# A change to a kernel

A Trainium2 kernel in Tile for eight cores. Each change is traced through the code before it is run; then its result is given, and at the end why.

## The inputs

From the reference program:

~~~python
D_MODEL = 1024
BATCH = 1
SEQ = 512
DEPTH = 2
MLA_HEADS = 8
MLA_Q_LORA = 256
MLA_KV_LORA = 128
MLA_NOPE = 64
MLA_ROPE = 32
MLA_V = 64
MLA_WIDTH = MLA_HEADS * MLA_V
DIFF_HEADS = 4
DIFF_HEAD_DIM = 64
DIFF_WIDTH = DIFF_HEADS * 2 * DIFF_HEAD_DIM
DIFF_ROT = DIFF_HEAD_DIM // 4
ROPE_THETA = 500000.0
Q_BLOCK = 128
DEEPNORM_ALPHA = (2 * DEPTH) ** 0.25
DEEPNORM_BETA = (8 * DEPTH) ** -0.25
LN_EPS = 1e-5
RMS_EPS = 1e-6
IN_SPLITS = (MLA_Q_LORA, MLA_KV_LORA, MLA_ROPE, MLA_WIDTH,
             DIFF_WIDTH, DIFF_WIDTH, DIFF_WIDTH, DIFF_WIDTH, 2 * D_MODEL)
IN_COLS = sum(IN_SPLITS)
kernel_name = "hybrid_mla_diffattn_gated_deepnorm"
_drawn_inputs = setup_float32
def setup_float32(seed: int = 0) -> dict:
    key = jax.random.key(0)
    ks = jax.random.split(key, 16)
    f32 = jnp.float32
    def nrm(k, shape, scale):
        return jax.random.normal(k, shape, f32) * scale
    return {
        "x": jax.random.normal(ks[0], (BATCH, SEQ, D_MODEL), f32),
        "w_in": nrm(ks[1], (DEPTH, D_MODEL, IN_COLS), D_MODEL ** -0.5),
        "g_q": 1.0 + nrm(ks[2], (DEPTH, MLA_Q_LORA), 0.02),
        "w_q_up": nrm(ks[3], (DEPTH, MLA_Q_LORA, MLA_HEADS * (MLA_NOPE + MLA_ROPE)), MLA_Q_LORA ** -0.5),
        "g_kv": 1.0 + nrm(ks[4], (DEPTH, MLA_KV_LORA), 0.02),
        "w_kv_up": nrm(ks[5], (DEPTH, MLA_KV_LORA, MLA_HEADS * (MLA_NOPE + MLA_V)), MLA_KV_LORA ** -0.5),
        "diff_lambda": nrm(ks[6], (DEPTH, 4, DIFF_HEAD_DIM), 0.1),
        "g_diff": 1.0 + nrm(ks[7], (DEPTH, 2 * DIFF_HEAD_DIM), 0.02),
        "w_branch_a": nrm(ks[8], (DEPTH, MLA_WIDTH, D_MODEL), MLA_WIDTH ** -0.5),
        "w_branch_b": nrm(ks[9], (DEPTH, DIFF_WIDTH, D_MODEL), DIFF_WIDTH ** -0.5),
        "b_merge": nrm(ks[10], (DEPTH, 2 * D_MODEL), 0.02),
        "w_out": nrm(ks[11], (DEPTH, D_MODEL, D_MODEL), D_MODEL ** -0.5 * DEEPNORM_BETA),
        "ln_gamma": 1.0 + nrm(ks[12], (DEPTH, D_MODEL), 0.02),
        "ln_beta": nrm(ks[13], (DEPTH, D_MODEL), 0.02),
    }
def setup_float32(seed=0):
    import zlib
    import numpy as np
    out = dict(_drawn_inputs(seed))
    spreads = {}
    factors = {'g_q': 8.0,
     'w_q_up': 3.677,
     'g_kv': 8.0,
     'w_kv_up': 3.32,
     'diff_lambda': 3.052,
     'g_diff': 8.0,
     'w_branch_a': 3.306,
     'b_merge': 8.0}
    for name, (base, spread) in spreads.items():
        noise = np.random.default_rng([zlib.crc32(name.encode()), seed]).standard_normal(out[name].shape)
        drawn = base * np.exp(spread * noise) if base else spread * noise
        out[name] = __import__('jax').numpy.asarray(drawn.astype(out[name].dtype))
    for name, factor in factors.items():
        out[name] = (out[name] * factor).astype(out[name].dtype)
    return out
def setup_inputs():
    return {k: jnp.asarray(v).astype(jnp.bfloat16) for k, v in setup_float32(0).items()}
~~~

## The kernel

This version passes the check below. Parts that the changes do not touch are left out, as marked.

~~~python
import math
import numpy as np
from concourse import mybir
import concourse.bass as bass
from concourse.replica_groups import PhysicalAddress, get_dma_mask_from_physical, logical_to_physical_core_id
BF = mybir.dt.bfloat16
HF = mybir.dt.float16
F32 = mybir.dt.float32
AF = mybir.ActivationFunctionType
ALU = mybir.AluOpType
AX = mybir.AxisListType
ROPE_THETA = 500000.0
# ... lines 13 to 51 left out
    by = {o[0]: o for o in ops}
# ... lines 53 to 97 left out
def kernel(tc, ins, outs):
# ... lines 99 to 111 left out
    with tc.sbuf_pool(name="const", bufs=1) as cp, \
# ... lines 113 to 120 left out
            return ps_s.tile([128, 512], F32, name="pS", tag="s")
        def pA():
            return ps_a.tile([128, 512], F32, name="pA", tag="a")
        def pT(dt=HF):
            return ps_t.tile([128, 1024], dt, name="pT", tag="t")
        held = []
        hold = [False]
        gate = [None]
        def ld(out, in_):
# ... lines 130 to 133 left out
            if gate[0] is not None:
                tc.add_manual_dep(i.ins, gate[0].ins.name, mybir.DependencyInfo(mybir.DependencyClass.Sync, mybir.DependencyReason.DATA), reason="load order")
# ... lines 136 to 142 left out
        def load_mla(l):
            w = wp.tile([128, 2, 96], BF, name=f"wqraw{l}")
            ld(out=w[:], in_=ins["w_q_up"][l, :, :].rearrange("(k p) c -> p k c", p=128))
            wkv = wp.tile([128, 128], BF, name=f"wkv{l}")
# ... lines 147 to 149 left out
        def prep_mla(l, after=None):
            w, wq = mraw[l][0], wqs[l]
# ... lines 152 to 166 left out
        def load_gates(l):
            wg = wp.tile([128, 8, 256], BF, name="wg", tag="wg")
            for j in range(2):
                ld(out=wg[:, 4 * j:4 * j + 4, :], in_=w_in[l, j * 512:(j + 1) * 512, bass.ds(pid * 256 + 2976, 256)].rearrange("(k p) c -> p k c", p=128))
            return wg
# ... lines 172 to 192 left out
        gqk = cp.tile([128, 2, 256], BF, name="gqk")
        for t in range(4):
# ... lines 195 to 197 left out
            if t == 2:
                ld(out=gqk[0:64, :, :].rearrange("p l c -> p (l c)"), in_=ins["g_q"][:, :].rearrange("l c -> (l c)").partition_broadcast(64))
        ld(out=gqk[64:128, :, 0:128], in_=ins["g_kv"][:, :].rearrange("l c -> (l c)").partition_broadcast(64).rearrange("p (l c) -> p l c", l=2))
        hmat = cp.tile([128, 4, 128], HF, name="hmat")
        ld(out=hmat[:], in_=hm_d[:, :, :])
        idh, perm = hmat[:, 0, :], hmat[:, 1, :]
# ... lines 204 to 223 left out
        wg = load_gates(0)
        mraw.append(load_mla(1))
        wba, wbb = load_branches(0)
        pmat = cp.tile([128, 2, 128], HF, name="pmat")
# ... lines 228 to 233 left out
        def release(after):
            gate[0] = after
            for o, i in held:
                ld(out=o, in_=i)
            gate[0] = None
        negh = cp.tile([128, 2], F32, name="negh")
        nc.gpsimd.memset(negh[:], -0.5)
        ybs = [cp.tile([128, 8, 64], HF, name=f"ybs{l}") for l in range(2)]
        for l in range(2):
            nc.gpsimd.memset(ybs[l][:], 0.0)
        yhl = [cp.tile([128, 2, 64], HF, name=f"yhl{t}") for t in range(4)]
# ... lines 245 to 251 left out
        def warm(T, n, w=512):
            for _ in range(n):
                nc.tensor.matmul(T[:, 0:w], lhsT=wz[:, 0:128], rhs=wz[:, 0:w], start=True, stop=True)
# ... lines 255 to 261 left out
        C = pA()
        C2 = pA()
        warm(C, 10, 256)
        nc.vector.memset(C[0:64, 256:257], 16e-3)
# ... lines 266 to 271 left out
        def x_tr(T, t):
            for k in range(8):
                nc.tensor.transpose(T[:, k * 128:(k + 1) * 128], xall[:, t, k * 128:(k + 1) * 128], idb[:])
        def x_ev(T, t):
            iv = T[:].rearrange("p (k f) -> p k f", k=8)
            (nc.scalar.copy if t in (1, 3) else nc.vector.tensor_copy)(out=xT[:, :, t * 128:(t + 1) * 128], in_=iv)
        def xt_tile():
            return ps_s.tile([128, 1024], BF, name="xt", tag="s")
        warm(C, 3, 256)
        xt0 = xt_tile()
        x_tr(xt0, 0)
        x_ev(xt0, 0)
        warm(C, 1, 256)
        def c_mm(lhs, wc, KO, i0, n):
            i = i0
            for k in range(8):
                for h in range(2):
                    nc.tensor.matmul((C, C2)[h][h * 64:(h + 1) * 64, 0:256], lhsT=lhs(k), rhs=wc[:, KO[k], h * 256:(h + 1) * 256], start=i == 0, stop=i == n - 1)
                i += 1
        colls, blocks, arrive = {}, {}, []
        def enter(key, outs_, n):
            blocks[key] = tc.collective(replica_groups=G8, shared_outs=[o[:] for o in outs_], sems=n, stream=key)
            colls[key] = blocks[key].__enter__()
        def close(key):
            blocks[key].__exit__(None, None, None)
        def a2a(dst, src, i):
            cc = colls["y"]
            inc = cc.remote_dma_broadcast_einops(dst, src, remote_sem=cc.sems[i], rearrange="R P S F -> S P R F")
            arrive.append((i, inc, dst))
        KT = [(k % 2) * 4 + k // 2 for k in range(8)]
        KO = list(range(8))
        c_mm(lambda k: xTo0[:, k, :], wc, KT, 0, 8)
        bmh = cp.tile([128, 2, 2], F32, name="bmh")
        cl = cp.tile([128, 256], F32, name="cl")
        nc.vector.memset(cl[64:128, 128:192], 0.0)
# ... lines 307 to 318 left out
        late, khi = {}, []
# ... lines 320 to 324 left out
        def late_loads(after):
            gate[0] = after
            late["wba"], late["wbb"] = load_branches(1)
            late["wo"] = load_out(1)
            gate[0] = None
        for l in range(2):
            last = l == 1
            nv = 1 if last else 2
            junk = sp.tile([128, 384], BF, name="junk")
            junkd = sp.tile([128, 129], BF, name="junkd")
            wq_d, wk_d, wv_d, wgb = wd
            wkv = mraw[l][1]
            def X(k, a=0, n=512):
                return xT[:, k, a:a + n] if l == 0 else xT[k // 4][:, k % 4, a:a + n]
            def xq(k, a=0, n=256):
                return (xT[:, k, :] if l == 0 else xT[k // 4][:, k % 4, :])[:, bass.ds(par_t * 256 + a, n)]
            ops = []
            def op(name, eng, dur, deps, fn, rel=0.0, alloc=None, uses=(), lat=0.0):
                ops.append((name, eng, dur, tuple(deps), fn, rel, alloc, tuple(uses), lat))
            PS = {}
# ... lines 345 to 351 stand in the diff
            qkr = sp.tile([128, 768], HF, name="qkr")
            ds = [sp.tile([128, 2], F32, name=f"ds{u}") for u in range(2)]
            rs = [sp.tile([128, 1], F32, name=f"rs{t}") for t in range(4)]
            rr = [sp.tile([128, 1], F32, name=f"rr{t}") for t in range(4)]
            gts = [sp.tile([128, 8, 64], GD, name=f"gts{l}{j}") for j in range(2)]
            gtg = [sp.tile([128, 8, 64], GD, name=f"gtg{l}{j}") for j in range(2)]
            o2 = [sp.tile([128, 128], F32, name=f"o2{u}") for u in range(2)]
            dr = [sp.tile([128, 2], F32, name=f"dr{u}") for u in range(2)]
            obm = [sp.tile([128, 1], F32, name=f"obm{u}") for u in range(2)]
            obr = [sp.tile([128, 1], F32, name=f"obr{u}") for u in range(2)]
            yb = [sp.tile([128, 128], HF, name=f"yb{u}") for u in range(2)]
            gsab = sp.tile([128, 512], F32, name="gsab")
            th = sp.tile([128, 512], F32, name="th")
            VD = sp.tile([128, 4, 128], HF, name="VD")
            V = sp.tile([128, 2, 256], HF, name="V")
            kh = sp.tile([128, 512], HF, name="kh")
            qh = sp.tile([128, 512], HF, name="qh")
            kl = sp.tile([128, 512], HF, name="kl")
            qf = sp.tile([128, 512], F32, name="qf")
            ql = sp.tile([128, 512], HF, name="ql")
# ... lines 372 to 378 stand in the diff
            rstd = sp.tile([128, 1], F32, name="rstd")
# ... lines 380 to 449 stand in the diff
            op("kc", "D", 0.35, ["kde"], lambda: nc.vector.tensor_mul(out=qkc[:, 256:768], in0=qk[:, 256:768], in1=cs[:, 0, :]))
            op("qc", "D", 0.2, ["qde"], lambda: nc.vector.tensor_mul(out=qkc[:, 0:256], in0=qk[:, 0:256], in1=cs[:, 0, qs]))
            op("ks", "D", 0.6, ["rk"], lambda: nc.vector.tensor_mul(out=qks[:, 256:768], in0=PS["RK"][:], in1=cs[:, 1, :]), uses=["RK"])
            op("qs", "D", 0.35, ["rq"], lambda: nc.vector.tensor_mul(out=qks[:, 0:256], in0=PS["RQ"][:, 0:256], in1=cs[:, 1, qs]), uses=["RQ"])
            op("ka", "D", 0.35, ["ks", "kc"], lambda: nc.vector.tensor_add(out=qkr[:, 256:768], in0=qkc[:, 256:768], in1=qks[:, 256:768]))
            op("qa", "D", 0.2, ["qs", "qc"], lambda: nc.vector.tensor_add(out=qkr[:, 0:256], in0=qkc[:, 0:256], in1=qks[:, 0:256]))
            for t in range(4):
                def f(t=t):
                    for k in range(8):
                        vd_last[0] = mm_(PS["VD"][:, t * 128:(t + 1) * 128], lhsT=X(k, t * 128, 128), rhs=wv_d[:, KO[k], :], start=k == 0, stop=k == 7)
                    if l == 1 and t == 2:
                        late_loads(vd_last[0])
                op(f"vd{t}", "P", 0.53, [f"vd{t - 1}"] if t else ["kdb"], f, rel=R["vd"], alloc=("a", "VD") if t == 0 else None, uses=["VD"])
            op("vde", "A", 0.5, ["vd3"], lambda: nc.scalar.copy(out=VD[:], in_=PS["VD"][:].rearrange("p (t v) -> p t v", t=4)), uses=["VD"])
            for t in range(4):
                def f(t=t):
                    for k in range(8):
                        mm_(PS["G"][:, t * 64:(t + 1) * 64], lhsT=X(k, t * 128, 128), rhs=wga[:, KO[k], :], start=k == 0, stop=k == 7)
                op(f"ga{t}", "P", 0.3, [f"ga{t - 1}"] if t else ["vd0"], f, rel=R["ga"], alloc=("a", "G") if t == 0 else None, uses=["G"])
            for u in range(2):
                def f(u=u):
                    for k in range(8):
                        mm_(PS["G"][:, 256 + u * 128:256 + (u + 1) * 128], lhsT=xq(k, u * 128, 128), rhs=wgb[:, KO[k], :], start=k == 0, stop=k == 7)
                op(f"gb{u}", "P", 0.53, ["ga3" if u == 0 else "gb0"], f, rel=R["gb"], uses=["G"])
            op("gth", "A", 0.5, ["gb1"], lambda: nc.scalar.activation(out=th[:], in_=PS["G"][:], func=AF.Tanh, scale=0.5), uses=["G"])
            op("gs", "D", 0.6, ["gth"], lambda: nc.vector.scalar_tensor_tensor(out=gsab[:], in0=th[:], scalar=1.0, in1=PS["G"][:], op0=ALU.add, op1=ALU.mult), uses=["G"])
            gsb = sp.tile([128, 256], F32, name="gsb")
            def f():
                for u in range(2):
                    nc.gpsimd.tensor_mul(out=gsb[:, u * 128:(u + 1) * 128], in0=gsab[:, 256 + u * 128:256 + (u + 1) * 128], in1=gds[:, l, :])
            op("gsb", "G", 0.85, ["gs"] + (["lam1"] if l == 0 else []), f)
            def soft_ops(n, sdep, rs_ap, out_key, ev):
                st_ = {}
                def f1():
                    st_["nm"] = pp.tile([128, 1], F32, name="nm", tag="nm")
                    nc.vector.reduce_max(st_["nm"][:], PS[n][:], axis=AX.X, negate=True)
                def f2():
                    st_["P"] = pp.tile([128, 512], HF, name="P", tag="P")
                    nc.scalar.activation(out=st_["P"][:], in_=PS[n][:], func=AF.Exp, bias=st_["nm"][:], accum_out=rs_ap)
                def f3():
                    for k in range(4):
                        nc.tensor.transpose(PS["T" + n][:, k * 128:(k + 1) * 128], st_["P"][:, k * 128:(k + 1) * 128], idh)
                def f4():
                    st_["PT"] = pp.tile([128, 4, 128], HF, name="PT", tag="PT")
                    iv = PS["T" + n][:, 0:512].rearrange("p (k f) -> p k f", k=4)
                    if ev == "A":
                        nc.scalar.copy(out=st_["PT"][:], in_=iv)
                    else:
                        nc.vector.tensor_copy(out=st_["PT"][:], in_=iv)
                op("x" + n, "D", 0.6, [sdep], f1, uses=[n])
                op("e" + n, "A", 0.67, ["x" + n], f2, uses=[n])
                op("t" + n, "P", 0.26, ["e" + n], f3, alloc=("t", "T" + n), uses=["T" + n])
                op(out_key, ev, 0.5 if ev == "A" else 0.35, ["t" + n], f4, uses=["T" + n])
                return st_
            sdst = []
            for u in range(2):
                for m in range(2):
                    n = f"S{u}{m}"
                    def f(u=u, m=m, n=n):
                        ml_ = slice(m * 64, (m + 1) * 64)
                        mm_(PS[n][:], lhsT=qkr[ml_, u * 128:(u + 1) * 128], rhs=qkr[ml_, 256:768], start=True, stop=True)
                    op("m" + n, "P", PM, ["ka", "qa"] + (["mS00"] if n != "S00" else []), f, alloc=("s", n), uses=[n])
                    st_ = soft_ops(n, "m" + n, ds[u][:, m:m + 1], "p" + n, "D")
                    def f(u=u, m=m, st_=st_):
                        o = u * 256 + m * 128
                        for k in range(4):
# ... lines 516 to 538 stand in the diff
                sdeps = ["qh", "kh", "khr"]
            else:
                op("qf", "D", 0.6, ["q"], lambda: nc.vector.tensor_mul(out=qf[:], in0=PS["Q"][:], in1=tm[:]), uses=["Q"])
# ... lines 542 to 548 stand in the diff
                nc.scalar.copy(out=V[:, 0, :], in_=PS["VO"][:, 0:256])
            op("vh", "A", 0.27, ["v"], f, uses=["VO"])
            if not last:
                op("vl", "D", 0.35, ["vh"], lambda: nc.vector.tensor_sub(out=V[:, 1, :], in0=PS["VO"][:, 0:256], in1=V[:, 0, :]), uses=["VO"])
            for t in range(4):
                n = f"M{t}"
                def f(t=t, n=n):
                    sl = slice(t * 128, (t + 1) * 128)
                    mm_(PS[n][:], lhsT=qh[:, sl], rhs=kh[:], start=True, stop=last)
                    if not last:
                        mm_(PS[n][:], lhsT=qh[:, sl], rhs=kl[:], start=False, stop=False)
                        mm_(PS[n][:], lhsT=ql[:, sl], rhs=kh[:], start=False, stop=True)
                op("m" + n, "P", PM if last else 3 * PM, sdeps + (["v"] if t == 3 else []), f, alloc=("s", n), uses=[n])
                st_ = soft_ops(n, "m" + n, rs[t][:], "p" + n, "A" if t == 3 else "D")
                def f(t=t, st_=st_):
                    i = 0
                    for k in range(4):
                        for s in range(nv):
                            mm_(PS[f"O{t % 2}"][:, t * 64:(t + 1) * 64], lhsT=st_["PT"][:, k, :], rhs=V[:, s, k * 64:(k + 1) * 64], start=i == 0, stop=i == 4 * nv - 1)
                            i += 1
                op("v" + n, "P", 0.13 * nv, ["p" + n, "vh" if last else "vl"] + ([f"y{t - 2}"] if t > 1 else []), f, alloc=("s", f"O{t}") if t < 2 else None, uses=[f"O{t % 2}"])
                def f(t=t):
                    Ot = PS[f"O{t % 2}"][:, t * 64:(t + 1) * 64]
                    nc.vector.scalar_tensor_tensor(out=yhl[t][:, bass.ds(par_v, 1), :].rearrange("p o v -> p (o v)"), in0=Ot, scalar=rr[t][:], in1=gsab[:, t * 64:(t + 1) * 64], op0=ALU.mult, op1=ALU.mult)
                op(f"r{n}", "D", 0.08, ["e" + n], lambda t=t: nc.vector.reciprocal(rr[t][:], rs[t][:]))
                op(f"y{t}", "D", 0.2, ["v" + n, "gs", f"r{n}"], f, uses=[f"O{t % 2}"])
            for h in range(2):
                def f(h=h):
                    for t in (2 * h, 2 * h + 1):
                        nc.tensor.transpose(PS[f"ya{h}"][0:YP, (t % 2) * 128:(t % 2 + 1) * 128], yhl[t][:].rearrange("p o v -> p (o v)"), idh)
                op(f"yt{h}", "P", 0.14, ["y0", "y1", "pM3"] if h == 0 else ["y2", "y3", "yt0"], f, alloc=("t", f"ya{h}"), uses=[f"ya{h}"])
            op("ye0", "A", 0.27, ["yt0"], lambda: nc.scalar.copy(out=yas[:, 0:4, :], in_=PS["ya0"][0:YP, 0:256].rearrange("p (s f) -> p s f", s=4)), uses=["ya0"])
            def f():
                nc.vector.tensor_copy(out=yas[:, 4:8, :], in_=PS["ya1"][0:YP, 0:256].rearrange("p (s f) -> p s f", s=4))
                a2a(yag[:], yas[:], 0)
            op("ye1", "D", 0.2, ["yt1", "ye0"], f, uses=["ya1"], lat=5.0)
            for u in range(2):
                def f(u=u):
                    nc.vector.reciprocal(dr[u][:], ds[u][:])
                    nc.vector.tensor_scalar_mul(out=dr[u][:, 1:2], in0=dr[u][:, 1:2], scalar1=nlam[:, l:l + 1])
                op(f"dr{u}", "D", 0.25, [f"eS{u}0", f"eS{u}1", "lam"], f)
                op(f"o2{u}", "A", 0.26, [f"dr{u}", f"vS{u}1"], lambda u=u: nc.scalar.activation(out=o2[u][:], in_=PS[f"OD{u}"][:, u * 256 + 128:u * 256 + 256], func=AF.Copy, scale=dr[u][:, 1:2]), uses=[f"OD{u}"])
                op(f"ob{u}", "D", 0.27, [f"o2{u}"], lambda u=u: nc.vector.scalar_tensor_tensor(out=ob[u][:, 0:128], in0=PS[f"OD{u}"][:, u * 256:u * 256 + 128], scalar=dr[u][:, 0:1], in1=o2[u][:], op0=ALU.mult, op1=ALU.add), uses=[f"OD{u}"])
                op(f"oq{u}", "A", 0.3, [f"ob{u}"], lambda u=u: nc.scalar.activation(out=junk[:, 0:129], in_=ob[u][:], func=AF.Square, scale=1.0 / math.sqrt(128.0), accum_out=obm[u][:]))
                def f(u=u):
                    nc.gpsimd.tensor_tensor(out=obr[u][:], in0=obm[u][:], in1=negh[:, 0:1], op=ALU.pow)
                op(f"or{u}", "G", 0.55, [f"oq{u}"], f)
                op(f"yb{u}", "D", 0.27, [f"or{u}", "gsb"], lambda u=u: nc.vector.scalar_tensor_tensor(out=yb[u][:], in0=ob[u][:, 0:128], scalar=obr[u][:], in1=gsb[:, u * 128:(u + 1) * 128], op0=ALU.mult, op1=ALU.mult))
            def f():
                for u in range(2):
                    nc.tensor.transpose(PS["yb"][:, u * 128:(u + 1) * 128], yb[u][:], idh)
            op("ybt", "P", 0.14, ["yb0", "yb1"], f, alloc=("t", "yb"), uses=["yb"])
            def f():
                ye = nc.scalar.copy(out=ybs[l][:, bass.ds(par_s * 4, 4), :], in_=PS["yb"][:, 0:256].rearrange("p (s f) -> p s f", s=4))
                a2a(ybg[:], ybs[l][:], 1)
                if l == 1:
                    gate[0] = ye
                    load_ln(1)
                    gate[0] = None
            op("ybe", "A", 0.3, ["ybt"], f, uses=["yb"], lat=4.0)
            for j in range(2):
                for q_ in range(8):
                    def f(j=j, q_=q_):
                        for k in (q_,):
                            mm_(PS[f"GM{j}"][:], lhsT=(late["wg"] if last else wg)[:, KO[k], j * 128:(j + 1) * 128], rhs=X(k), start=k == 0, stop=k == 7)
                    prev = [f"gm{j}{q_ - 1}"] if q_ else (["yt1", "gm07"] if j else ["k"])
                    op(f"gm{j}{q_}", "P", PM, prev, f, rel=R["gm"], alloc=("s", f"GM{j}") if q_ == 0 else None, uses=[f"GM{j}"])
                def f(j=j):
                    nc.scalar.activation(out=gts[j][:], in_=PS[f"GM{j}"][:].rearrange("p (s f) -> p s f", s=8), func=AF.Tanh, scale=0.5, bias=bmh[:, l, j:j + 1])
                    a2a(gtg[j][:], gts[j][:], 2 + j)
                op(f"gt{j}", "A", 0.57, [f"gm{j}7"] + (["lam1"] if l == 0 else []), f, uses=[f"GM{j}"], lat=0.0 if j == 0 else 2.0)
            wq = wqs[l]
            if l == 0:
                op("wqp", "G", 0.7, ["crs"], lambda: prep_mla(0, pw[0]), rel=4.5)
                def f():
                    for i in range(2):
                        m_ = nc.gpsimd.tensor_mul(out=lpr[:, i], in0=dlv[:, i, :, 0, :], in1=dlv[:, i, :, 1, :])
                        tc.add_manual_dep(m_.ins, khi[0].ins.name, mybir.DependencyInfo(mybir.DependencyClass.NoSync, mybir.DependencyReason.SCHED_ONLY), reason="order")
                op("lam0", "G", 0.8, ["klr"], f, rel=17.0)
                def f():
                    m_ = nc.gpsimd.tensor_scalar_mul(out=bmh[:], in0=bmr[:], scalar1=0.5)
                    tc.add_manual_dep(m_.ins, khi[0].ins.name, mybir.DependencyInfo(mybir.DependencyClass.NoSync, mybir.DependencyReason.SCHED_ONLY), reason="order")
                    prep_mla(1, khi[0])
                    for i in range(2):
                        m_ = nc.gpsimd.tensor_scalar_mul(out=gds[:, i, :], in0=gdr[:, i, :], scalar1=1.0 - lam_init[i])
                        tc.add_manual_dep(m_.ins, khi[0].ins.name, mybir.DependencyInfo(mybir.DependencyClass.NoSync, mybir.DependencyReason.SCHED_ONLY), reason="order")
                op("lam1", "G", 2.0, ["lam0"], f)
                def f():
                    nc.vector.reduce_sum(lsum[:], lpr[:].rearrange("p l a d -> p (l a) d"), axis=AX.X)
                    nc.scalar.activation(out=lexp[:], in_=lsum[:], func=AF.Exp)
                    for i in range(2):
                        nc.vector.tensor_sub(out=nlam[:, i:i + 1], in0=lexp[:, 2 * i + 1:2 * i + 2], in1=lexp[:, 2 * i:2 * i + 1])
                        nc.vector.tensor_scalar_add(out=nlam[:, i:i + 1], in0=nlam[:, i:i + 1], scalar1=-lam_init[i])
                op("lam", "D", 1.0, ["lam0"], f)
# ... lines 643 to 649 stand in the diff
            arrive.clear()
            close("y")
            if last:
                enter("o", og, 2)
            else:
                xT = [cp.tile([128, 4, 512], HF, name=f"xT1{b}") for b in range(2)]
                enter("x", xT, 2)
            if l == 1:
                wba, wbb, wo = late["wba"], late["wbb"], late["wo"]
            SPLIT = 384
            OUT = [pA(), pA()]
            cols = [slice(0, SPLIT), slice(SPLIT, 512)]
            wid = [SPLIT, 512 - SPLIT]
            for b in range(2):
                o_ = OUT[b][:, 0:wid[b]]
                if l == 0:
                    nc.tensor.matmul(o_, lhsT=pmat[:, 0, :], rhs=xo[:, cols[b]], start=True, stop=False)
# ... lines 667 to 673 left out
            mh = [sp.tile([128, 4, 64], HF, name=f"mh{b}") for b in range(2)]
            ZA = [None, None]
            yap = sp.tile([128, 4, 64], HF, name="yap")
            ybo = sp.tile([128, 4, 64], HF, name="ybo")
            ZB = [pS(), pS()]
            yav = yag[:].rearrange("p (q o) f -> p q o f", o=2)
            nc.vector.tensor_add(out=yap[:], in0=yav[:, :, 0, :], in1=yav[:, :, 1, :])
            nc.vector.tensor_copy(out=ybo[:], in_=ybg[:].rearrange("p (h q) f -> p h q f", q=2)[:, :, bass.ds(pid_v // 4, 1), :].rearrange("p h q f -> p h (q f)"))
# ... lines 682 to 693 left out
            if l == 0:
                gate[0] = za_i
# ... lines 696 to 701 left out
                gate[0] = None
            for b in range(2):
                zv = [z[b][:, 0:256].rearrange("p (d f) -> p d f", d=4) for z in (ZA, ZB)]
                nc.vector.scalar_tensor_tensor(out=ma[:, b], in0=gtg[b][:, 0:4, :], scalar=1.0, in1=zv[0], op0=ALU.add, op1=ALU.mult)
                nc.vector.scalar_tensor_tensor(out=mb[:, b], in0=gtg[b][:, 4:8, :], scalar=1.0, in1=zv[1], op0=ALU.add, op1=ALU.mult)
# ... lines 707 to 720 left out
            ssum = lambda b: nc.vector.reduce_sum(sm[b][:], OUT[b][:, 0:wid[b]], axis=AX.X)
# ... lines 722 to 726 left out
            warm(W, 2, 256)
# ... lines 728 to 737 left out
            warm(W, 0 if last else 7)
# ... lines 739 to 741 left out
            for b in range(2):
                nc.vector.scalar_tensor_tensor(out=zc[:, cols[b]], in0=OUT[b][:, 0:wid[b]], scalar=mu[:], in1=lng[:, l, 0, cols[b]], op0=ALU.subtract, op1=ALU.mult)
            halves = [slice(0, 256), slice(256, 512)]
            if last:
                xf = [sp.tile([128, 256], BF, name=f"xf{b}") for b in range(2)]
                for b, hs in enumerate(halves):
                    nc.vector.scalar_tensor_tensor(out=xf[b][:], in0=zc[:, hs], scalar=rst[:], in1=lng[:, l, 1, hs], op0=ALU.mult, op1=ALU.add)
                order.__exit__(None, None, None)
                cc = colls["o"]
                for arm in tc.SwitchCoreId([mybir.EngineType.Pool], n=128):
# ... lines 752 to 756 left out
                    for b in range(2):
                        cc.remote_dma(og[b][:, rank, :], xf[b][:], remote_sem=cc.sems[b], pid=int(to.pnc), routing_id=int(to.rid), dma_engine_mask=mask[rank])
                    if rank == 0:
                        for b in range(2):
                            cc.wait_inc(cc.sems[b], sum(bin(m).count("1") for m in mask), acquire=[og[b][:]])
                close("o")
# ... lines 763 to 767 left out
            else:
                x1h = cp.tile([128, 512], HF, name="x1h")
                x1l = cp.tile([128, 512], HF, name="x1l")
                xTl = [cp.tile([128, 4, 64], HF, name=f"xTl{b}") for b in range(2)]
                xTh = [cp.tile([128, 4, 64], HF, name=f"xTh{b}") for b in range(2)]
                cc = colls["x"]
                for b, hs in enumerate(halves):
                    tx = pT()
                    nc.vector.scalar_tensor_tensor(out=x1h[:, hs], in0=zc[:, hs], scalar=rst[:], in1=lng[:, l, 1, hs], op0=ALU.mult, op1=ALU.add)
                    for j in range(2):
                        nc.tensor.transpose(tx[:, j * 128:(j + 1) * 128], x1h[:, b * 256 + j * 128:b * 256 + (j + 1) * 128], idh)
                    xc_i = nc.scalar.copy(out=xTh[b][:], in_=tx[:, 0:256].rearrange("p (k f) -> p k f", k=4))
                    inc = cc.remote_dma_broadcast_einops(xT[b][:].rearrange("p k (r f) -> p k r f", r=8), xTh[b][:], remote_sem=cc.sems[b], repeat="R p k f -> S p k R f")
                for b in range(2):
                    cc.wait_inc(cc.sems[b], inc, acquire=[xT[b][:]])
                close("x")
                gate[0] = xc_i
                wd1[2] = load_d(1, 2)
                wd1[3] = load_d(1, 3)
                gate[0] = None
                C = pA()
                C2 = pA()
                nc.vector.memset(C[0:64, 256:257], 16e-3)
                KO = KT
                for hs in halves:
                    nc.vector.scalar_tensor_tensor(out=zc[:, hs], in0=zc[:, hs], scalar=rst[:], in1=lng[:, l, 1, hs], op0=ALU.mult, op1=ALU.add)
                    nc.vector.tensor_sub(out=x1l[:, hs], in0=zc[:, hs], in1=x1h[:, hs])
                c_mm(lambda k: xTh[k // 4][:, k % 4, :], wc, KO, 0, 16)
                for b, hs in enumerate(halves):
                    tx = pT()
                    for j in range(2):
                        nc.tensor.transpose(tx[:, j * 128:(j + 1) * 128], x1l[:, b * 256 + j * 128:b * 256 + (j + 1) * 128], idh)
# ... lines 800 to 802 left out
~~~

## The check

Each version is built for the chip and then run in the instruction-level simulator with its race detector on. The run must end, and the outputs must be finite and agree with the reference within bounds. A version can fail by a data race, a semaphore race, a deadlock, NaN or inf, wrong values, a read of memory that it has not written, or a refusal by the build. The simulator fills memory that was never written with NaN and refuses most reads of bytes that still belong to an earlier tile. Tile gives a tile its slot at its first write; tiles of one tag take their slots in the order in which the code first writes them, while other ready work may be reordered; a deadlock over slots is found when the kernel is built. The race detector takes semaphore waits and drains, with what follows from them, as order. Queue order serves between TensorE's matmuls and transposes, except in the row-tile case below; on another engine it does not order a compute instruction's write after an earlier compute instruction's read, whatever the distance. It also counts as data races, when nothing orders them, two engines on one PSUM bank and 32-partition quadrant, reads included; two matmuls from different row tiles of one tiling mode into one bank and quadrant; and two Pool instructions in which different Q7 cores both read or both write the same 16 partitions, the cores being counted from each operand's start partition. A wait on an engine's compute instruction covers its earlier compute instructions. Most reads of SBUF or PSUM bytes last written under another tensor's name are refused, padding included.

## Change 1, to the kernel above

~~~diff
--- before.py
+++ after.py
@@ -345,7 +345,7 @@
             PM = 0.263
             YP = 128
             GD = HF if last else F32
-            R = dict(q=7.2, kdb=0.0, qd=4.0, vd=9.0, ga=9.8, gb=11.3, gm=13.0) if l == 0 else dict(q=0.0, kdb=1.5, qd=0.0, vd=2.0, ga=2.0, gb=2.0, gm=2.0)
+            R = dict(q=6.8, kdb=0.0, qd=3.0, vd=8.4, ga=9.2, gb=10.7, gm=12.5) if l == 0 else dict(q=0.0, kdb=1.5, qd=0.0, vd=2.0, ga=2.0, gb=2.0, gm=2.0)
             qk = sp.tile([128, 768], HF, name="qk")
             qkc = sp.tile([128, 768], HF, name="qkc")
             qks = sp.tile([128, 768], HF, name="qks")
@@ -372,7 +372,7 @@
             yas = sp.tile([YP, 8, 64], HF, name=f"yas{l}")
             yag = cp.tile([YP, 8, 64], HF, name=f"yag{l}")
             ybg = cp.tile([128, 8, 64], HF, name="ybg", tag="ybg")
-            cg = sp.tile([128, 2, 2, 2, 512], HF, name="cg")
+            cg = [sp.tile([128, 2, 2, 512], HF, name=f"cg{i}") for i in range(nv)]
             mm_ = nc.tensor.matmul
             qs = bass.ds(par_v * 256, 256)
             ms = [sp.tile([128, 1], F32, name="ms")]
@@ -380,70 +380,75 @@
             ra = sp.tile([128, 32], F32, name="ra")
             rb = sp.tile([128, 32], F32, name="rb")
             chl = sp.tile([128, 2, 256], HF, name="chl")
-            csend = sp.tile([128, 4 * nv, 64], HF, name=f"csend{l}")
+            if last:
+                nc.vector.memset(chl[64:128, 0, 128:192], 0.0)
+            csend = [sp.tile([128, 4, 64], HF, name=f"csend{i}") for i in range(nv)]
             op("csq", "A", 0.45, [], lambda: nc.scalar.activation(out=junk[0:64, 0:257], in_=C[0:64, 0:257], func=AF.Square, scale=1.0 / 16.0, accum_out=ms[0][0:64, :]))
             def f():
                 nc.vector.tensor_copy(out=kvc[64:128, 0:128], in_=C2[64:128, 0:128])
                 nc.vector.scalar_tensor_tensor(out=junkd[64:128, :], in0=kvc[64:128, :], scalar=1.0 / 128.0, in1=kvc[64:128, :], op0=ALU.mult, op1=ALU.mult, accum_out=ms[0][64:128, :])
             op("ckq", "D", 0.4, [], f)
             pw = []
+            cd = chl[:, 0, :] if last else cl
             op("crs", "G", 0.55, ["csq", "ckq"], lambda: pw.append(nc.gpsimd.tensor_tensor(out=rstd[:], in0=ms[0][:], in1=negh[:, 0:1], op=ALU.pow)))
             def f():
                 nc.vector.tensor_mul(out=ra[64:128, :], in0=C2[64:128, 128:160], in1=krt[64:128, 0:32])
                 nc.vector.tensor_mul(out=rb[64:128, 0:16], in0=C2[64:128, 144:160], in1=krt[64:128, 32:48])
                 nc.vector.tensor_mul(out=rb[64:128, 16:32], in0=C2[64:128, 128:144], in1=krt[64:128, 48:64])
                 for c in (192, 224):
-                    nc.vector.tensor_add(out=cl[64:128, c:c + 32], in0=ra[64:128, :], in1=rb[64:128, :])
+                    nc.vector.tensor_add(out=cd[64:128, c:c + 32], in0=ra[64:128, :], in1=rb[64:128, :])
             op("ckr", "D", 0.6, ["ckq"], f)
             def f():
-                nc.vector.scalar_tensor_tensor(out=cl[64:128, 0:128], in0=C2[64:128, 0:128], scalar=rstd[64:128, :], in1=gqk[64:128, l, 0:128], op0=ALU.mult, op1=ALU.mult)
-                nc.vector.scalar_tensor_tensor(out=cl[0:64, :], in0=C[0:64, 0:256], scalar=rstd[0:64, :], in1=gqk[0:64, l, :], op0=ALU.mult, op1=ALU.mult)
-                nc.vector.tensor_copy(out=chl[:, 0, :], in_=cl[:])
+                nc.vector.scalar_tensor_tensor(out=cd[0:64, :], in0=C[0:64, 0:256], scalar=rstd[0:64, :], in1=gqk[0:64, l, :], op0=ALU.mult, op1=ALU.mult)
+                nc.vector.scalar_tensor_tensor(out=cd[64:128, 0:128], in0=C2[64:128, 0:128], scalar=rstd[64:128, :], in1=gqk[64:128, l, 0:128], op0=ALU.mult, op1=ALU.mult)
                 if not last:
-                    nc.vector.tensor_sub(out=chl[:, 1, :], in0=cl[:], in1=chl[:, 0, :])
-            op("ccl", "D", 1.15, ["crs", "ckr"] + (["xc2"] if l == 0 else []), f)
-            def f():
-                for s in range(nv):
+                    nc.vector.tensor_copy(out=chl[:, 0, :], in_=cl[:])
+            op("ccl0", "D", 0.7 if last else 1.0, ["crs", "ckr"], f)
+            if not last:
+                op("ccl1", "D", 0.35, ["ccl0"], lambda: nc.vector.tensor_sub(out=chl[:, 1, :], in0=cl[:], in1=chl[:, 0, :]))
+            for i in range(nv):
+                def f(i=i):
                     for j in range(2):
-                        o = (s * 2 + j) * 128
-                        nc.tensor.transpose(PS["ct"][:, o:o + 128], chl[:, s, j * 128:(j + 1) * 128], idh)
-            op("ctr", "P", 0.3, ["ccl"], f, alloc=("t", "ct"), uses=["ct"])
-            def f():
-                cs_i = nc.vector.tensor_copy(out=csend[:], in_=PS["ct"][:, 0:256 * nv].rearrange("p (k f) -> p k f", k=4 * nv))
-                cc = colls["c"]
-                inc = cc.remote_dma_broadcast_einops(cg[:, 0:nv].rearrange("p s j g (r f) -> p (s j g) r f", r=8), csend[:], remote_sem=cc.sems[0], repeat="R p k f -> S p k R f")
-                cc.wait_inc(cc.sems[0], inc, acquire=[cg[:, 0:nv]])
-                close("c")
-                enter("y", [yag, ybg] + gtg, 4)
-                if l == 0:
-                    release(cs_i)
-                else:
-                    gate[0] = cs_i
-                    late["wg"] = load_gates(1)
-                    gate[0] = None
-            op("cg", "D", 0.35, ["ctr"], f, uses=["ct"], lat=2.4 if last else 3.9)
-            def f():
-                for k in range(4):
-                    mm_(PS["KD"][:], lhsT=wk_d[:, KO[k], :], rhs=X(k), start=k == 0, stop=False)
+                        nc.tensor.transpose(PS[f"ct{i}"][:, j * 128:(j + 1) * 128], chl[:, i, j * 128:(j + 1) * 128], idh)
+                op(f"ctr{i}", "P", 0.15, [f"ccl{i}"], f, alloc=("t", f"ct{i}"), uses=[f"ct{i}"])
+                def f(i=i):
+                    cs_i = (nc.vector.tensor_copy if i else nc.scalar.copy)(out=csend[i][:], in_=PS[f"ct{i}"][:, 0:256].rearrange("p (k f) -> p k f", k=4))
+                    cc = colls["c"]
+                    cinc.append(cc.remote_dma_broadcast_einops(cg[i][:].rearrange("p j g (r f) -> p (j g) r f", r=8), csend[i][:], remote_sem=cc.sems[i], repeat="R p k f -> S p k R f"))
+                    if i < nv - 1:
+                        return
+                    for j in range(nv):
+                        cc.wait_inc(cc.sems[j], cinc[j], acquire=[cg[j][:]])
+                    close("c")
+                    enter("y", [yag, ybg] + gtg, 4)
+                    if l == 0:
+                        release(cs_i)
+                    else:
+                        gate[0] = cs_i
+                        late["wg"] = load_gates(1)
+                        gate[0] = None
+                op(f"cg{i}", "AD"[i], (0.3, 0.25)[i], [f"ctr{i}"] + (["cg0"] if i else []), f, uses=[f"ct{i}"], lat=(2.3, 3.4)[i])
+            cinc = []
+            cN = f"cg{nv - 1}"
+            def kd(k0, k1, t0, t1):
+                for k in range(k0, k1):
+                    mm_(PS["KD"][:, t0:t1], lhsT=wk_d[:, KO[k], :], rhs=X(k, t0, t1 - t0), start=k == 0, stop=k == 7)
             if l == 0:
                 for t in range(1, 4):
-                    op(f"xt{t}", "P", 0.5, [f"xt{t - 1}"] if t > 1 else [], lambda t=t: x_tr(PS[f"xt{t}"], t), rel=(0.0, 0.0, 0.5, 1.5)[t], alloc=("s", f"xt{t}", xt_tile), uses=[f"xt{t}"])
-                    op(f"xc{t}", "A" if t != 2 else "D", 0.95 if t != 2 else 0.6, [f"xt{t}"] + (["ckr"] if t == 2 else []), lambda t=t: x_ev(PS[f"xt{t}"], t), uses=[f"xt{t}"])
-                op("kw", "P", 0.6, ["xt3"], lambda: warm(PS["KD"], 2), rel=2.0, alloc=("s", "KD"), uses=["KD"])
-                op("kw4", "P", 0.3, ["kw", "ctr"], lambda: warm(PS["KD"], 1), uses=["KD"])
-                op("kda", "P", 4 * PM, ["kw4", "xc1", "xc2", "xc3"], f, rel=3.4, uses=["KD"])
+                    op(f"xt{t}", "P", 0.5, [f"xt{t - 1}"] if t > 1 else [], lambda t=t: x_tr(PS[f"xt{t}"], t), rel=(0.0, 0.0, 0.5, 1.0)[t], alloc=("s", f"xt{t}", xt_tile), uses=[f"xt{t}"])
+                    op(f"xc{t}", "A" if t != 2 else "D", 0.95 if t != 2 else 0.6, [f"xt{t}"] + (["ccl1"] if t == 2 else []), lambda t=t: x_ev(PS[f"xt{t}"], t), uses=[f"xt{t}"])
+                op("kw", "P", 0.6, ["xt3"], lambda: warm(PS["KD"], 2), rel=1.5, alloc=("s", "KD"), uses=["KD"])
+                op("kda", "P", 4 * PM, ["kw", "xc1"], lambda: kd(0, 8, 0, 256), rel=1.9, uses=["KD"])
+                op("kdb", "P", 4 * PM, ["kda", "ctr1", "xc2", "xc3"], lambda: kd(0, 8, 256, 512), uses=["KD"])
             else:
-                op("kda", "P", 4 * PM, [], f, alloc=("s", "KD"), uses=["KD"])
-            def f():
-                for k in range(4, 8):
-                    mm_(PS["KD"][:], lhsT=wk_d[:, KO[k], :], rhs=X(k), start=False, stop=k == 7)
-            op("kdb", "P", 4 * PM, ["kda"], f, rel=R["kdb"], uses=["KD"])
+                op("kda", "P", 4 * PM, [], lambda: kd(0, 4, 0, 512), alloc=("s", "KD"), uses=["KD"])
+                op("kdb", "P", 4 * PM, ["kda"], lambda: kd(4, 8, 0, 512), rel=R["kdb"], uses=["KD"])
             op("kde", "A", 0.5, ["kdb"], lambda: nc.scalar.copy(out=qk[:, 256:768], in_=PS["KD"][:]), uses=["KD"])
             for h in range(2):
                 def f(h=h):
                     for k in range(4 * h, 4 * h + 4):
                         mm_(PS["QD"][:, 0:256], lhsT=wq_d[:, KO[k], :], rhs=xq(k), start=k == 0, stop=k == 7)
-                op(("qda", "qd")[h], "P", 2.1 * PM, ["kda"] if h == 0 else ["qda", "kdb"], f, rel=R["qd"] if l == 0 or h == 0 else 1.5, alloc=("s", "QD") if h == 0 else None, uses=["QD"])
+                op(("qda", "qd")[h], "P", 2.1 * PM, ["kdb" if l == 0 else "kda"] if h == 0 else ["qda", "kdb"], f, rel=R["qd"] if l == 0 or h == 0 else 1.5, alloc=("s", "QD") if h == 0 else None, uses=["QD"])
             op("qde", "D", 0.35, ["qd"], lambda: nc.vector.tensor_scalar_mul(out=qk[:, 0:256], in0=PS["QD"][:, 0:256], scalar1=0.125), uses=["QD"])
             op("rk", "P", PM, ["kde"], lambda: mm_(PS["RK"][:], lhsT=perm, rhs=qk[:, 256:768], start=True, stop=True), alloc=("s", "RK"), uses=["RK"])
             op("rq", "P", PM / 2, ["qde"], lambda: mm_(PS["RQ"][:, 0:256], lhsT=perm, rhs=qk[:, 0:256], start=True, stop=True), alloc=("s", "RQ"), uses=["RQ"])
@@ -516,23 +521,20 @@
                             mm_(PS[f"OD{u}"][:, o:o + 128], lhsT=st_["PT"][:, k, :], rhs=VD[:, k, :], start=k == 0, stop=k == 3)
                     op(f"v{n}", "P", 0.26, ["p" + n, "vde"] + ([f"v{sdst[-1]}"] if m else ["ga0"]), f, alloc=(("a", "s")[u], f"OD{u}") if not m else None, uses=[f"OD{u}"])
                     sdst.append(n)
-            def f():
-                i = 0
-                for s in range(nv):
+            for s in range(nv):
+                def f(s=s):
                     for j in range(2):
-                        mm_(PS["Q"][:], lhsT=wq[:, j, :], rhs=cg[:, s, j, 0, :], start=i == 0, stop=i == 2 * nv - 1)
-                        i += 1
-            op("q", "P", 2 * nv * PM, ["cg", "wqp"], f, rel=R["q"], alloc=("s", "Q"), uses=["Q"])
-            def f():
-                for s in range(nv):
-                    mm_(PS["K"][0:64, :], lhsT=wkv[:, 0:64], rhs=cg[:, s, 0, 1, :], start=s == 0, stop=s == nv - 1)
-            op("k", "P", nv * PM, ["q"], f, alloc=("s", "K"), uses=["K"])
+                        mm_(PS["Q"][:], lhsT=wq[:, j, :], rhs=cg[s][:, j, 0, :], start=s == 0 and j == 0, stop=s == nv - 1 and j == 1)
+                op("q" if s == nv - 1 else "q0", "P", 2 * PM, [f"cg{s}", "wqp"] + (["q0"] if s else []), f, rel=R["q"] if s == nv - 1 else 0.0, alloc=("s", "Q") if s == 0 else None, uses=["Q"])
+                def f(s=s):
+                    mm_(PS["K"][0:64, :], lhsT=wkv[:, 0:64], rhs=cg[s][:, 0, 1, :], start=s == 0, stop=s == nv - 1)
+                op("k" if s == nv - 1 else "k0", "P", PM, ["q" if s == nv - 1 else "q0"] + (["k0"] if s else []), f, alloc=("s", "K") if s == 0 else None, uses=["K"])
             def f():
                 for t in range(4):
                     for s in range(nv):
-                        mm_(PS["VO"][:, t * 64:(t + 1) * 64], lhsT=cg[:, s, 0, 1, t * 128:(t + 1) * 128], rhs=wkv[:, 64:128], start=s == 0, stop=s == nv - 1)
+                        mm_(PS["VO"][:, t * 64:(t + 1) * 64], lhsT=cg[s][:, 0, 1, t * 128:(t + 1) * 128], rhs=wkv[:, 64:128], start=s == 0, stop=s == nv - 1)
             op("v", "P", 0.3, ["k"], f, alloc=("s", "VO"), uses=["VO"])
-            op("khr", "G", 0.6, ["cg"], lambda: nc.gpsimd.tensor_copy(out=kh[64:128, :], in_=cg[64:128, 0, 1, 1, :]), rel=R["q"])
+            op("khr", "G", 0.6, ["cg0"], lambda: nc.gpsimd.tensor_copy(out=kh[64:128, :], in_=cg[0][64:128, 1, 1, :]))
             if last:
                 op("qh", "D", 0.6, ["q"], lambda: nc.vector.tensor_mul(out=qh[:], in0=PS["Q"][:], in1=tm[:]), uses=["Q"])
                 op("kh", "A", 0.5, ["k"], lambda: nc.scalar.copy(out=kh[0:64, :], in_=PS["K"][0:64, :]), uses=["K"])
@@ -542,7 +544,7 @@
                 op("qh", "A", 0.5, ["qf"], lambda: nc.scalar.copy(out=qh[:], in_=qf[:]))
                 op("kh", "A", 0.5, ["k"], lambda: nc.scalar.copy(out=kh[0:64, :], in_=PS["K"][0:64, :]), uses=["K"])
                 op("kl", "D", 0.6, ["kh"], lambda: nc.vector.tensor_sub(out=kl[0:64, :], in0=PS["K"][0:64, :], in1=kh[0:64, :]), uses=["K"])
-                op("klr", "G", 0.6, ["khr"], lambda: khi.append(nc.gpsimd.tensor_copy(out=kl[64:128, :], in_=cg[64:128, 1, 1, 1, :])))
+                op("klr", "G", 0.6, ["khr", cN], lambda: khi.append(nc.gpsimd.tensor_copy(out=kl[64:128, :], in_=cg[1][64:128, 1, 1, :])))
                 op("ql", "D", 0.6, ["qh"], lambda: nc.vector.tensor_sub(out=ql[:], in0=qf[:], in1=qh[:]))
                 sdeps = ["qh", "kh", "khr", "kl", "klr", "ql"]
             def f():
@@ -643,7 +645,7 @@
             else:
                 op("wqp", "G", 0.0, [], lambda: None)
                 op("lam", "D", 0.0, [], lambda: None)
-            enter("c", [cg[:, 0:nv]], 1)
+            enter("c", cg, nv)
             place(ops, PS, {"s": (pS, 4), "t": (pT, 2), "a": (pA, 2)})
             for i, inc, dst in sorted(arrive, key=lambda a: (a[0] + 1) % 3):
                 colls["y"].wait_inc(colls["y"].sems[i], inc, acquire=[dst])
~~~

### Trace

1. Hunks in order.
 (a) The layer 0 release times in `R` shrink.
 (b) `cg` becomes `nv` tiles `[128,2,2,512]` HF.
 (c) `chl` gets a memset on the last layer, and `csend` becomes `nv` tiles `csend0`, `csend1`, whose names no longer carry `l`.
 (d) `cd` is `chl[:,0,:]` on the last layer and `cl` otherwise. `ccl` is split into `ccl0`/`ccl1`, `ctr` into `ctr{i}` with PSUM tiles `ct{i}` (tag t, 2 slots), and `cg` into `cg{i}` with one semaphore each.
 (e) On layer 0 `kda`/`kdb` split by token columns instead of k. `kw4` goes, and `qda` now follows `kdb`.
 (f) `q`/`k` split into `q0`,`k0`,`q`,`k`. `v`, `khr` and `klr` are reindexed.
 (g) `enter("c", cg, nv)`.

2. Hunk (a). Are these times anything but planning hints? They enter only as `rel` of `op`. The body of `place` is left out, but data order comes from Tile's tracking of tiles. They can change emission order, which step 6 uses.

3. Hunk (c)/(d), coverage of `chl` on the last layer. Is any element read unwritten?
 `ctr0` reads `chl[:, 0, 0:256]` on 128 partitions. Rows 0-63, columns 0-255 come from the `C` scalar_tensor_tensor. Rows 64-127 get columns 0-127 from `C2`, 128-191 from the memset, and 192-223 and 224-255 from `for c in (192, 224)`. That is all 256. `chl[:,1]` stays unwritten, and `range(nv)` is `range(1)`, so nothing reads it.
 On layer 0 `cl` has its old memset and the same writers. The copy fills `chl[:,0]` and `ccl1` fills `chl[:,1]`.
 Swapping the two scalar_tensor_tensor lines changes no bytes.

4. Operand legality. The HF output `cd` is in SBUF, so the 4-byte PSUM write rule does not apply. `in0` is PSUM and `in1` is `gqk`, so only one tensor input comes from PSUM. `rstd[64:128]` and `gqk[64:128]` start in one quadrant, and `ra`/`rb` likewise. The last layer formerly rounded fp32 `cl` into HF by a copy; now the fp32-internal engine rounds once into HF, giving the same value.

5. Shapes of the send. `ct{i}` is `[128,1024]` HF, one bank. j=0 writes columns 0-127 and j=1 writes 128-255; `0:256` viewed as 4x64 has k = 2j+g, with g=0 the q tokens and g=1 the kv tokens. `csend[i]` is `[128,4,64]`. The destination `"p j g (r f) -> p (j g) r f"` is `[128,4,8,64]`, so j and g agree. The reads are `cg[s][:, j, 0, :]` for q, `cg[s][:, 0, 1, :]` for latent kv, and `cg[s][64:128, 1, 1, :]` for the rope rows: the old indices with s taken out.
 `nc.scalar.copy` for i=0 and `nc.vector.tensor_copy` for i=1 read separate banks `ct0` and `ct1`, so no bank is shared.

6. Semaphores and waits. `cinc` is bound after the loop but before `place` calls any `f`; `cg1` lists `cg0` among its deps, so `cinc[0]` belongs to `sems[0]`. Layer 0: both broadcasts are issued before `for j in range(nv): cc.wait_inc(cc.sems[j], cinc[j], acquire=[cg[j][:]])`. Layer 1: one broadcast, one wait. `enter("c", cg, nv)` gives 2 and then 1 semaphores, matching. Each semaphore carries one broadcast per block, so different sends cannot fill one count.
 Question: can `q0` or `khr` (dep `cg0`) be emitted before `cg1`'s body, where `cg[0]` is acquired? `cg0` carries `lat=2.3`, while `ccl1` (0.35), `ctr1` (0.15) and `cg1` (0.25) are short. Unless `lat` also delays `cg1`, the wait is emitted well before. If it does, `cg1` becomes ready together with `khr`; but `q0` needs `wqp`, which has `rel=4.5` and 0.7 duration on the Pool queue `khr` shares. By rough planned times `cg0` ends near 2.6 and its latency near 4.9, so `cg1` goes near 4.9 and `khr`/`q0` near 5.2. The margin is thin under that reading, and `place` is left out. No printed line shows an inversion; the risk remains open.

7. Reuse of `csend0` across layers. The old name was `csend{l}`; now layer 1's `nc.scalar.copy` may land on bytes that layer 0's broadcast read. Is that write ordered after the remote reads? Every peer waits on its `c` semaphores before its `q`, `k`, scores and `yas`, and its `y` send derives from them. This core waits for all `y` arrivals (`for i, inc, dst in sorted(arrive...)`) before layer 1's `C` is complete and `csend0` is written. So semaphores chain peer receipt to this write. The same chain keeps a peer's layer 1 write of `cg0` behind this core's layer 0 reads, since `q`, `k`, `v`, `khr` and `klr` all feed `yas`.

8. KD by columns. Layer 0 `kda` runs k=0..7 on columns 0-255 with `start=k == 0, stop=k == 7`; it needs tokens 0-255, that is tiles 0 and 1, and `xc1` is a dep. `kdb` does columns 256-511 after `xc2`, `xc3`. Does `kdb`'s start damage `kda`? The Trainium skill on PSUM says `first_mm` clears the written bits of the whole bank, not the data; `kda`'s group has ended, so its sums stay. Each column gets all eight products, and `kde` follows `kdb`. Layer 1 keeps columns 0-511 with k 0-3 then 4-7: one start at 0, one stop at 7.

9. `q0`/`q` accumulation. Layer 0: start at s=0, j=0; then (0,1) and (1,0) continue; stop at (1,1), four products. K starts at s=0 and stops at s=1. Q and K are separate one-bank tiles, so other starts interleaved between them do not clear their bits. On the last layer the names are `q` and `k`, allocated at s=0. `GM0` depends on `k`, and `qf` on `q`, both complete groups.

10. Slots. Holding Q and K from `q0` takes two of four s slots until `cg1` arrives. Does `cg1` need an s slot? It needs `ctr1` (tag t) and `ccl1` (DVE). `xt2` is freed by `xc2` after `ccl1`, which waits on `crs` only. KD takes `xt0`'s slot, freed earlier. No cycle. `ct0` and `ct1` fit the two t slots.

11. Dependency names. `ctr1`, `ccl1` and `klr`'s `cN` (`cg1`) are used only where nv=2; `khr` uses `cg0`, which both layers have. The removed `kw4` listed `kw` and `ctr`; `kda` now lists `kw`, and `kdb` lists `ctr1`. SBUF does not grow: `csend` falls from 1536 to 1024 bytes and `cg` is unchanged in total.

12. Weighing. No certain fault was found. The riskiest new access is the read of `cg[0]` by `q0`/`khr`, closed by `cc.wait_inc(cc.sems[j], cinc[j], acquire=[cg[j][:]])` provided that body is emitted first, as the planned times suggest. Next comes the reuse of `csend0`, closed by the `y` waits. The forecast is a pass, with a race or an unwritten read as the remaining risk.

Verdict before the run: it passes the check (chance of passing: 75 in 100).

### Result

The version failed with a data race.

~~~text
concourse.bass_interp.WorkerRaceCondition: Worker process crashed during simulation: 3 (exit code 1), 4 (exit code 1), 5 (exit code 1)
Worker 3 raised bass_rust.RaceCondition: Multi-core race on cg0_308: prior op issued by core 2, current op issued by core 2 (detected on core 2)
READ(cg0_308) without proper synchronization with prior op WRITE(cg0_308) that updates collective_0_88 to 2, but this READ only waited on collective_0_88 >= 0.
Prior Instruction I-374 :  PL RemoteDMABroadcastHostgenTriggerAnt wait:S[monotonic_255]>=R[Pool_monotonic_255_cnt] out=[dt.float16@cg0_308_set:[[2048, 128], [1, 2048]]] in=[dt.float16@csend0_315_set:[[256, 128], [1, 256]]] contiguous_bytes=128 remote_sem=101 remote_sem_name=collective_0_88 local_sem_update=SyncUpdate(sync_type='semaphore', id=124, ant_name='DMAHOSTGEN3_88', update_mode='sem-add-imm', update_value=16, update_reg=None) src_stride_d=0 src_stride_i=262144 src_stride_j=128 dst_stride_s=128 dst_stride_i=262144 dst_stride_j=1024 dim_i=128 dim_j=4 dst_shared=False cce=0 cce_dtype=0 re [cut]
Current Instruction I-395 :  PE Matmult wait:S[DMAHOSTGEN0_88]>=16 out=[dt.float32@pS_394_set:[[512, 128], [1, 512]]] in=[dt.float16@cg0_308_set:[[2048, 128], [1, 512]], dt.bfloat16@wq0_124_set:[[256, 128], [1, 128]]] start_tensor_calc=True stop_tensor_calc=False tile_size=(128, 128) tile_position=(0, 0) ldweights=False  layer=timed_kernel
Prior Instruction Traceback:
File "kernel.py", line 649, in kernel
place(ops, PS, {"s": (pS, 4), "t": (pT, 2), "a": (pA, 2)})
File "kernel.py", line 95, in place
o[4]()
File "kernel.py", line 417, in f
cinc.append(cc.remote_dma_broadcast_einops(cg[i][:].rearrange("p j g (r f) -> p (j g) r f", r=8), csend[i][:], remote_sem=cc.sems[i], repeat="R p k f -> S p k R f"))
~~~

## Trying a fix

Worker 3 reports core 2's TensorE matmul I-395 reading `cg0_308` with only `collective_0_88 >= 0`; the broadcast I-374 writes it and raises that semaphore to 2. I-395 has start set and `wq0` as its other operand, so it is `q0`. Step 6 left this order open. `q0` needs `cg0` and `wqp`, but the change declares `wait_inc` for `cg[0]` only in `cg1`'s body, after the early return. `cg1` also depends on `cg0`, whose `lat` likely delayed it, so `q0` was emitted first. The declaration binds only later accesses. A repair must declare each wait before any reader of its tile; the body that sends does so, since `q0`, `k0` and `khr` all follow `cg0`. Making them depend on `cg1` would lose the split. The message is cut after `re`.

~~~diff
--- before.py
+++ after.py
@@ -416,8 +416,7 @@
                     cc = colls["c"]
                     cinc.append(cc.remote_dma_broadcast_einops(cg[i][:].rearrange("p j g (r f) -> p (j g) r f", r=8), csend[i][:], remote_sem=cc.sems[i], repeat="R p k f -> S p k R f"))
+                    cc.wait_inc(cc.sems[i], cinc[i], acquire=[cg[i][:]])
                     if i < nv - 1:
                         return
-                    for j in range(nv):
-                        cc.wait_inc(cc.sems[j], cinc[j], acquire=[cg[j][:]])
                     close("c")
                     enter("y", [yag, ybg] + gtg, 4)
~~~

`cg[0]` is now acquired inside the `cg0` body, before `q0`, `k0` or `khr` can be emitted, and `cg[1]` before `q` and `klr`. Counts and space stay the same. The second send reads `csend[1]` and writes `cg[1]`, not `cg[0]`, so the declaration for `cg[0]` does not hold it. The new risks are reads of `cg[0]` while block `c` is still open, and a fault the race hid, such as the reuse of `csend0` in layer 1 or altered numerics. A pass is likelier than not. Chance of passing: 73 in 100.

The patched version passed the check.

The run confirms that declaring each wait in the body that sends is enough for the check; it was not run on a chip. The patch cures the fault: `q0`, `k0` and `khr` follow `cg0` by dependency, so no planned time decides. It takes back no part of the change, and no other printed place needs mending. That `lat` held `cg1` back stays a guess at the left-out `place`.

## Why change 1 failed

The rule comes from the tools: `wait_inc`, as this kernel calls it, runs nothing. Of this core's reads and writes of the buffers in `acquire=`, it makes only those emitted after it wait for the count. The old kernel kept the broadcast and its `wait_inc` in one op, `cg`, on which `q` and `khr` depended.

On hardware the matmul could read stale bytes: the one wait printed on it does not hold it until every core's push has landed, and the Trainium skill's DMA page says only the full count means the data has landed.

The trace in hindsight. Step 6 went wrong. It asked the right question, answered "No printed line shows an inversion; the risk remains open", and still let rough planned times carry the forecast of a pass. It first allowed that `lat` might not delay `cg1`, although `lat` is a property of `cg0` and `cg1` lists `cg0` exactly as `q0` does. Under the other reading it set `cg1` near 4.9 and `q0` near 5.2, a 0.3 gap. That took `cg0` to end near 2.6, while `cg0` shares the Activation engine with `xc1` and `xc3` at 0.95 each, and `cg1` shares the Vector engine with other work. The printed code showed the hole: on layer 0 no dependency puts `q0` or `khr` after the body holding `cc.wait_inc(cc.sems[j], cinc[j], acquire=[cg[j][:]])`.

Step 12 then named this very access and called it closed "provided that body is emitted first", which no printed dependency provides. Step 7's "Every peer waits on its `c` semaphores before its `q`" rested on the same proviso and was false for `q0`. Step 10 says that `ccl1` waits on `crs` only; it lists `ccl0`, which lists `crs` and `ckr`, though neither needs an s slot and the conclusion is unchanged. The byte counts in step 11 recount correctly. The `csend0` reuse of step 7 also stands in the patched version, which met no fault there.

To carry over. When a collective's send and its `wait_inc` are split over separately scheduled ops, check that every op that must wait for the count before it reads or writes the acquired buffer is emitted after the declaration; where a scheduler picks the emission order, a dependency on the op that declares the wait makes this sure. A dependency on the sending op alone leaves the access without the wait for the count if it is emitted before the declaration.
